# A change to a kernel

A Trainium2 kernel in raw Bass. Each change is traced through the code before it is run; then its result is given, and at the end why.

## The inputs

From the reference program:

~~~python
D_MODEL = 1024
BATCH = 1
SEQ = 256
DEPTH = 1
GLA_HEADS = 4
GLA_DK = D_MODEL // 16
GLA_DV = D_MODEL // 8
GLA_LOWRANK = 16
GLA_TAU = 16.0
GLA_CHUNK = 64
MOBA_HEADS = 4
MOBA_DH = 128
MOBA_BLOCK = 256
MOBA_TOPK = 3
MOBA_QCHUNK = 32
NUM_BUCKETS = 32
MAX_DISTANCE = 128
MAX_EXACT = NUM_BUCKETS // 2
D_FF = 2816
FFN_RES = 0.5
EPS = 1e-6
N_MOD = 9
GLA_QK_W = GLA_HEADS * GLA_DK
GLA_V_W = GLA_HEADS * GLA_DV
MOBA_W = MOBA_HEADS * MOBA_DH
IN_SIZES = (GLA_QK_W, GLA_QK_W, GLA_V_W, GLA_LOWRANK, GLA_V_W, MOBA_W, MOBA_W, MOBA_W, D_MODEL, D_MODEL)
IN_WIDTH = sum(IN_SIZES)
GDN_HEADS = 4
GDN_HEAD_DIM = 128
MLSTM_HEADS = 4
MLSTM_HEAD_DIM = 128
GDN_W = GDN_HEADS * GDN_HEAD_DIM
MLSTM_W = MLSTM_HEADS * MLSTM_HEAD_DIM
CONV_WIDTH = 4
GDN_CHUNK = 64
MLSTM_CHUNK = 64
PROJ_SIZES = (3 * GDN_W, GDN_W, GDN_HEADS, GDN_HEADS,
              2 * MLSTM_W, MLSTM_W, MLSTM_W, MLSTM_HEADS, MLSTM_HEADS)
PROJ_DIM = sum(PROJ_SIZES)
MEM_TOKENS = 256
XA_HEADS = 4
def setup_inputs(seed=0):
    out = dict(first_inputs(seed))
    for name, value in second_inputs(seed + 1).items():
        if name != "x":
            out[name + "_2"] = value
    return out
def setup_inputs(seed=0):
    import zlib
    import numpy as np
    out = dict(_drawn_inputs(seed))
    spreads = {}
    factors = {'b_ada': 4.973,
     'norm_ff1': 5.728,
     'norm_mix': 3.671,
     'b_gla_lr': 7.547,
     'gla_norm': 7.993,
     'rel_bias': 2.795,
     'norm_ff2': 5.901,
     'norm_mix_w_2': 6.364,
     'gdn_norm_w_2': 64.886,
     'mlstm_i_bias_2': 64.0,
     'mlstm_norm_w_2': 200.0,
     'norm_xa_w_2': 37.061,
     'norm_mem_w_2': 31.955,
     'norm_ffn_w_2': 200.0,
     'norm_final_w_2': 183.164}
    for name, (base, spread) in spreads.items():
        noise = np.random.default_rng([zlib.crc32(name.encode()), seed]).standard_normal(out[name].shape)
        drawn = base * np.exp(spread * noise) if base else spread * noise
        out[name] = __import__('jax').numpy.asarray(drawn.astype(out[name].dtype))
    for name, factor in factors.items():
        out[name] = (out[name] * factor).astype(out[name].dtype)
    return out
~~~

## The kernel

This version passes the check below. Parts that the changes do not touch are left out, as marked.

~~~python
import math
from contextlib import ExitStack
import numpy as np
import concourse.bass as bass
from concourse import mybir
F32 = mybir.dt.float32
F32R = mybir.dt.float32r
U32 = mybir.dt.uint32
ALU = mybir.AluOpType
ACT = mybir.ActivationFunctionType
AX = mybir.AxisListType.X
EPS = 1e-6
NEG = -1e30
SLOT = 1024
NRAW = 6
# ... lines 16 to 19 left out
C_SIZE = 640 + 1024 + 128
# ... lines 21 to 42 left out
    def mark(self, ins):
        ins.then_inc(self.sem, 1)
        self.n += 1
        return (self.sem, id(self.sem), self.n)
# ... lines 47 to 52 left out
    def mark(self, ins):
        ins.then_inc(self.sem, 16)
        self.n += 16
        return (self.sem, id(self.sem), self.n)
class Arena:
# ... lines 58 to 60 left out
    def alloc(self, name, n):
        n = (n + 7) // 8 * 8
        assert name not in self.used, name
        self.free_list.sort(key=lambda x: x[0])
        for i in range(len(self.free_list)):
            a0, end, toks, j = self.free_list[i][0], self.free_list[i][0], [], i
            while j < len(self.free_list) and self.free_list[j][0] == end and end - a0 < n:
                end = self.free_list[j][1]
                toks = toks + self.free_list[j][2]
                j += 1
            if end - a0 >= n:
                last = self.free_list[j - 1]
                del self.free_list[i:j]
                if end > a0 + n:
                    self.free_list.append((a0 + n, end, last[2]))
                self.used[name] = (a0, a0 + n)
                return self.t[:, a0:a0 + n], toks
        raise MemoryError(f"{name} {n}: {sorted(self.free_list, key=lambda x: x[0])} {self.used}")
    def free(self, name, *toks):
        a, b = self.used.pop(name)
        self.free_list.append((a, b, [t for t in toks if t is not None]))
class Banks:
    def __init__(self, ps):
        self.ps, self.avail, self.tok = ps, list(range(8)), {}
    def take(self, n=1):
        for i in range(len(self.avail)):
            b = self.avail[i]
            run = [b + k for k in range(n)]
            if all(x in self.avail for x in run):
                for x in run:
                    self.avail.remove(x)
                return b, [self.tok.get(x) for x in run]
# ... lines 93 to 95 left out
    def give(self, b, n, *toks):
        for x in range(b, b + n):
            self.tok[x] = list(toks)
# ... lines 99 to 105 left out
def program(nc, D, out, ctx, tap):
# ... lines 107 to 117 left out
    Ft = sb("Ft", [128, FSIZE])
    ps = ctx.enter_context(nc.psum_tensor("ps", [128, 4096], F32))
    V = Queue(nc.vector, sem("s_v"))
    A = Queue(nc.scalar, sem("s_a"))
    T = Queue(nc.tensor, sem("s_t"))
    P = Queue(nc.gpsimd, sem("s_p"))
    S = Queue(nc.sync, sem("s_s"))
    F = Arena(Ft, FSIZE)
    PB = Banks(ps)
    def load(name, dst, src, q=A, *toks):
        s = DmaSem(sem("d_" + name))
        return s.mark(q(*toks).dma_start(dst, src))
    cst, _ = F.alloc("cst", C_SIZE)
    t_cst = load("cst", cst[:, 0:C_SIZE], D["consts"])
    ident = cst[:, C_ID:C_ID + 128]
# ... lines 133 to 135 left out
    vec, _ = F.alloc("vec", 56)
    vecs = vec.rearrange("p (v k) -> p v k", v=7)
    t_vec = load("vec", vec, D["vecs"])
    cc, _ = F.alloc("cc", 8)
    t_cc = load("cc", cc, D["c"])
    bcol, _ = F.alloc("bcol", 72)
    t_bcol = load("bcol", bcol, D["b_ada_col"])
    bcol9 = bcol.rearrange("p (c k) -> p c k", c=9)
# ... lines 144 to 149 stand in the diff
    def ada(*chunks):
        return [("ada", D["w_ada"][c, k], c, k) for c in chunks for k in range(8)]
    def weave(main, side):
        res, j = [], 0
# ... lines 154 to 187 left out
    cact, _ = F.alloc("cact", 8)
# ... lines 189 to 197 left out
    def free_raw(j, *toks):
        raw_free[j % NRAW] = list(toks)
        freed_raw.add(j)
        pump_loads()
    def prep(j):
        kind = stream[j][0]
        src = raw[:, (j % NRAW) * SLOT:(j % NRAW + 1) * SLOT]
        if kind == "w":
# ... lines 206 to 208 left out
            t1 = A.mark(A(loaded[j], spl_free[p]).activation(hi, src, ACT.Copy))
            t2 = V.mark(V(loaded[j], spl_free[p], t1).tensor_tensor(lo, src, hi.bitcast(F32),
                                                                    ALU.subtract))
            spl_of[j] = (p, hi, lo, [t1, t2])
            free_raw(j, t2)
        elif kind == "ada":
            c, k = stream[j][2:]
            acc = accs[c % 2]
            if k == 0:
                assert c < 2 or c - 2 in ada_done
                t = V.mark(V(loaded[j], t_cact, acc_free[c % 2]).tensor_scalar(
                    acc, src, cact[:, 0:1], None, ALU.mult))
            else:
                t = V.mark(V(loaded[j], ada_tok[c][0]).scalar_tensor_tensor(
                    acc, src, cact[:, k:k + 1], acc, ALU.mult, ALU.add))
            ada_tok[c] = (t, k)
            free_raw(j, t)
        else:
            spl_of[j] = (None, src, None, [loaded[j]])
# ... lines 228 to 248 left out
    def release(slot, tok):
        j, p = slot[0], slot[1]
        if p is None:
            free_raw(j, tok)
        else:
            spl_free[p] = tok
    pump_loads()
    modc, _ = F.alloc("modc", 72)
    modc9 = modc.rearrange("p (c k) -> p c k", c=9)
    gain, _ = F.alloc("gain", 24)
    gain3 = gain.rearrange("p (c k) -> p c k", c=3)
    mod_tok, G, g_tok = {}, {}, {}
    def ada_finish(c):
        acc, ready = accs[c % 2], ada_tok[c][0]
        if c % 3 != 2:
# ... lines 264 to 270 left out
            t = V.mark(V(t, t_bcol).tensor_tensor(modc9[:, c, :], o[:, 0:8], bcol9[:, c, :], ALU.add))
            PB.give(b, 1, t)
            if c % 3 == 1:
                t = V.mark(V(t, t_vec).scalar_tensor_tensor(
                    gain3[:, c // 3, :], modc9[:, c, :], 1.0, vecs[:, (V_FF1, V_MIX, V_FF2)[c // 3], :],
                    ALU.add, ALU.mult))
            mod_tok[c] = t
        else:
            g, w0 = F.alloc(f"G{c // 3}", 1024)
            tb = load(f"bg{c}", g, bc(D["b_ada"][c:c + 1, :], [128, 1024]), P, w0)
# ... lines 281 to 287 left out
            t = V.mark(V(t, tb).tensor_tensor(g, o, g, ALU.add))
            PB.give(b, 2, t)
            if c != 5:
                t = V.mark(V(t).tensor_scalar(g, g, 0.5, None, ALU.mult))
            G[c // 3], g_tok[c // 3] = g, t
        ada_done.add(c)
    def ada_poll():
# ... lines 295 to 323 stand in the diff
        for q in range(4):
            b, w = PB.take()
# ... lines 326 to 334 stand in the diff
            for k in (kk, kk + 1):
                d, oo = u[:, (k - kk) * 256:(k - kk + 1) * 256], o[:, (k - kk) * 256:(k - kk + 1) * 256]
                g1, s1 = gcol[:, k:k + 1], None if scol is None else scol[:, k:k + 1]
                if q % 2:
                    tv = V.mark(V(t, ctok, reads[1]).tensor_scalar(
                        d, oo, g1, s1, ALU.mult, ALU.bypass if s1 is None else ALU.add))
                elif s1 is None:
                    tv = A.mark(A(t, ctok, reads[0]).activation(d, oo, ACT.Copy, scale=g1))
                else:
                    tv = A.mark(A(t, ctok, reads[0]).activation(d, oo, ACT.Identity, scale=g1, bias=s1))
            ta = tv
            PB.give(b, 1, ta, tv)
            ts = split_into(hi[:, q * 512:(q + 1) * 512], lo[:, q * 512:(q + 1) * 512], u, ta, tv, war)
# ... lines 348 to 358 stand in the diff
            a, b = w_hi[:, k * 128:(k + 1) * 128], w_lo[:, k * 128:(k + 1) * 128]
            x, y = x_hi[:, k * 256:(k + 1) * 256], x_lo[:, k * 256:(k + 1) * 256]
            T(wtok, ready[k], war).matmul(o, a, x, start=(k == 0), stop=False)
            T().matmul(o, a, y, start=False, stop=False)
# ... lines 363 to 373 left out
    def proj_col(x_hi, x_lo, ready, evac, n, war=None, after=None):
        for i in range(n):
# ... lines 376 to 380 left out
            if after:
                after()
    def proj_row(x_hi, x_lo, ready, evac, n, after=None):
        for i in range(n):
# ... lines 385 to 387 left out
            for part in range(4):
# ... lines 389 to 393 left out
                if after:
                    after()
# ... lines 396 to 398 left out
        def f(o, t):
            return A.mark(A(t, war).activation(dst, o, ACT.Copy, scale=scale))
        return f
    h_, _ = F.alloc("h", 2048)
# ... lines 403 to 421 stand in the diff
        ap, w = F.alloc(name, n)
        return ap, load(name, ap[:, 0:n], bc(src, [128, n]), P, w)
    mem_kv = {}
    def memory_kv():
# ... lines 426 to 436 left out
        for i in range(2):
            bs = [PB.take() for _ in range(2)]
# ... lines 439 to 448 left out
        mem_kv["tok"] = A.last
    def memory_norm():
        mem_, wm = F.alloc("mem", 2048)
        mem = mem_.rearrange("p (r n) -> p r n", r=2)
        t_mem = load("mem", mem, D["mem"].rearrange("(r p) n -> p r n", p=128), S, wm)
# ... lines 454 to 460 stand in the diff
        while which == 0 and len(ada_done) < 2:
            advance()
            ada_poll()
        ada_poll()
        ready = norm_cols(h, h_tok, gain3[:, g, :], modc9[:, c0, :], [mod_tok[c0], mod_tok[c0 + 1]],
                          name, uhi, ulo, T.last)
        accb, accw = [], []
        for _ in range(4):
# ... lines 469 to 491 left out
        for f in range(22):
# ... lines 493 to 498 left out
            ta = A.mark(A(t, sfree[f % 2]).activation(sg[f % 2][0], o[:, 0:256], ACT.Silu))
            tv = V.mark(V(t, ta, pfree[f % 2]).tensor_tensor(pr[f % 2][0], o[:, 256:512], sg[f % 2][0],
                                                             ALU.mult))
            sfree[f % 2] = tv
            PB.give(b, 1, ta, tv)
            p = f % 4
            hid[f] = split_into(mhi[:, p * 256:(p + 1) * 256], mlo[:, p * 256:(p + 1) * 256],
                                pr[f % 2][0], tv, hfree[p])
# ... lines 507 to 509 left out
            ada_poll()
        down(21)
        m_free = T.last
        ada_poll()
# ... lines 514 to 520 stand in the diff
                PB.give(accb[2 * n + r], 1, tr)
        F.free(f"G{g}", V.last)
        h_tok[0] = toks
# ... lines 524 to 538 stand in the diff
        sq, w = F.alloc("hn_sq" + name, n)
        st, w2 = F.alloc("hn_st" + name, 4 * n_heads)
# ... lines 541 to 550 stand in the diff
        F.free("hn_st" + name, t)
        return t
    def step(gens):
        while gens:
            g = gens.pop(0)
# ... lines 556 to 579 left out
    def make_bias():
# ... lines 581 to 585 left out
        toks = []
# ... lines 587 to 602 left out
        for r, base, off, n in ((0, 255, 0, 128), (1, 127, 128, 256)):
            src = bass.AP(skew.tensor, skew.offset + base, [(2047, 128), (512, 4), (1, n)])
            t2 = s2.mark(A(t, wb).dma_start(b4[:, :, off:off + n], src))
        for off in (0, 256):
            t3 = P.mark(P(t2).affine_select(out=b4[:, :, off:off + 128], in_=b4[:, :, off:off + 128],
# ... lines 608 to 610 left out
    def gla(st):
# ... lines 612 to 624 left out
        ta = A.mark(A(t, w1_).activation(e1, o, ACT.Abs))
        ta = A.mark(A(ta).activation(e1, e1, ACT.Exp, scale=-1.0))
        ta = A.mark(A(ta).activation(e1, e1, ACT.Ln, bias=1.0))
        tv = V.mark(V(t, ta, w).scalar_tensor_tensor(la, o, 0.0, e1, ALU.min, ALU.subtract))
        PB.give(b, 1, tv)
        F.free("e1", tv)
# ... lines 631 to 635 left out
        for d in range(2):
            for r in range(2):
                m = T(tv, t_cst, wb).matmul(o[:, d * 256:(d + 1) * 256], la3[:, r, d * 128:(d + 1) * 128],
# ... lines 639 to 644 left out
        ax_, wx = F.alloc("ax", 512)
        at = at_.rearrange("p (m i) -> p m i", m=8)
        t_at = P.mark(P(w).memset(at_, 0.0))
        yield
        def products(x, y, xt, mask):
# ... lines 650 to 658 left out
            t2 = V.mark(V(t, t_at, t_cst, V.last).copy_predicated(
# ... lines 660 to 664 left out
        _, t_last = products(gq, gk, [st["gq_tok"], st["gk_tok"]], mask8(ident))
# ... lines 666 to 713 left out
        toks = []
# ... lines 715 to 760 left out
    def moba(st):
        mq, mk, mv, b4, bt = st["mq"], st["mk"], st["mv"], st["bias"], st["bias_tok"]
        L_, w = F.alloc("L", 1536)
        L = L_.rearrange("p (h n) -> p h n", h=4)
# ... lines 765 to 783 left out
        for r in range(2):
            for hh in range(4):
                c = slice(128, 384) if r else slice(0, 128)
                k = r * 4 + hh
                ta = A.mark(A(t).activation(L[:, hh, c], L[:, hh, c], ACT.Exp, bias=sm[:, k:k + 1],
                                            accum_out=sm[:, 8 + k:9 + k]))
        t = V.mark(V(ta).reciprocal(sm[:, 16:24], sm[:, 8:16]))
        t1 = V.mark(V(t).tensor_tensor(L[:, :, 0:128], L[:, :, 0:128],
                                       bc(sm[:, 16:20].unsqueeze(2), [128, 4, 128]), ALU.mult))
        t2 = V.mark(V(t).tensor_tensor(L[:, :, 128:384], L[:, :, 128:384],
# ... lines 794 to 829 left out
    wlr, _ = F.alloc("wlr", 256)
    wlr_tok = load("wlr", wlr[0:16, :], D["w_gla_lr"])
    bgl, _ = F.alloc("bgl", 256)
# ... lines 833 to 836 left out
    def block1_mix():
        st = {}
        ada_poll()
        ready = norm_cols(h, h_tok[0], gain3[:, 1, :], modc9[:, 3, :], [mod_tok[3], mod_tok[4]],
                          "mix", uhi, ulo, T.last)
# ... lines 842 to 848 left out
        for r in range(2):
            m = T(t, t_cst, wb).transpose(o[0:16, r * 128:(r + 1) * 128], gr[:, r * 16:r * 16 + 16], ident)
# ... lines 851 to 855 left out
        gq, _, wq = view("gq", 2, 256)
        gk, _, wk = view("gk", 2, 256)
# ... lines 858 to 864 left out
        _, st["gv"], wv = view("gv", 2, 512)
# ... lines 866 to 873 left out
        for nm in ("mq", "mk"):
            _, st[nm], w = view(nm, 4, 256)
# ... lines 876 to 878 left out
            proj_col(uhi, ulo, ready, evm, 4, after=tick)
        _, st["mv"], wm_ = view("mv", 2, 512)
# ... lines 881 to 883 left out
        proj_row(uhi, ulo, ready, evmv, 1, after=tick)
        gens.append(moba(st))
        gog, gog3, w = view("gog", 2, 512)
        gn, tg = row_bc("gn", 128, D["gla_norm"])
# ... lines 888 to 891 left out
        proj_row(uhi, ulo, ready, evg, 1, after=tick)
        st["gog"], st["gog_raw"], st["gn"], st["gn_tok"] = gog, gg, gn, tg
# ... lines 894 to 899 left out
        proj_col(uhi, ulo, ready, evs, 16, after=tick)
# ... lines 901 to 908 left out
        free = [[wp, wg], [wp, wg]]
        mready, war = [], T.last
        for n in range(8):
# ... lines 912 to 914 left out
            for src, sl, c, rt in ((st["oaT"], sa, 0, st["oaT_tok"]), (st["obT"], sm_, 256, st["obT_tok"])):
                for k in range(4):
                    a = sl[2][:, (n % 2) * 512 + k * 128:(n % 2) * 512 + k * 128 + 128]
                    m = T(sl[4], rt, wb).matmul(PB.ap(b)[:, c:c + 256], a, src[:, k * 256:(k + 1) * 256],
# ... lines 919 to 924 left out
            tv = V.mark(V(half, t1, free[n % 2]).tensor_tensor(
# ... lines 926 to 928 left out
            tm = V.mark(V(tv).tensor_tensor(mrg[:, y:y + 256], pr[:, x:x + 256], pr[:, x + 256:x + 512],
                                            ALU.add))
            ts = split_into(mhi[:, n * 256:(n + 1) * 256], mlo[:, n * 256:(n + 1) * 256],
                            mrg[:, y:y + 256], tm, war)
            PB.give(b, 1, tv)
            free[n % 2] = ts
            mready.append(ts)
        F.free("sg", V.last)
        for nm in ("pr", "mrg"):
            F.free(nm, free[0], free[1])
# ... lines 939 to 945 stand in the diff
    def stage_cols(src, toks, name, hi, lo, war):
        ready = []
        uf, wu = F.alloc("uf_" + name, 1024)
        reads = [wu, wu]
        for q in range(4):
            b, w = PB.take()
            o = PB.ap(b)
            for k in range(2):
                for r in range(2):
                    m = T(w, toks, t_cst).transpose(
                        o[:, k * 256 + r * 128:k * 256 + r * 128 + 128],
                        src[:, r, (2 * q + k) * 128:(2 * q + k) * 128 + 128], ident)
            t = T.mark(m)
            u = uf[:, (q % 2) * 512:(q % 2) * 512 + 512]
            ta = A.mark(A(t, reads[q % 2]).activation(u, o, ACT.Copy))
            PB.give(b, 1, ta)
            ts = split_into(hi[:, q * 512:(q + 1) * 512], lo[:, q * 512:(q + 1) * 512], u, ta, war)
# ... lines 963 to 966 left out
    def scalars16(st, ready):
        b16, w = F.alloc("b16", 24)
        t0 = P.mark(P(w).memset(b16, 0.0))
        s = DmaSem(sem("d_b16"))
        for c, nm in ((0, "gdn_dt_bias_2"), (8, "mlstm_i_bias_2"), (12, "mlstm_f_bias_2"),
                      (16, "gdn_a_log_2")):
            tb = s.mark(P(t0).dma_start(b16[:, c:c + 4], bc(D[nm], [128, 4])))
# ... lines 974 to 979 left out
        t = V.mark(V(t, tb, w).tensor_tensor(X, o[:, 0:32].rearrange("p (r c) -> p r c", r=2),
                                             bc(b16[:, 0:16].unsqueeze(1), [128, 2, 16]), ALU.add))
        PB.give(b, 1, t)
        ta = A.mark(A(t, w2).activation(ln_, X_, ACT.Abs))
        ta = A.mark(A(ta).activation(ln_, ln_, ACT.Exp, scale=-1.0))
        te = A.mark(A(tb).activation(b16[:, 20:24], b16[:, 16:20], ACT.Exp))
        ta = A.mark(A(ta).activation(ln_, ln_, ACT.Ln, bias=1.0))
# ... lines 987 to 990 left out
        t1 = V.mark(V(ta, t, w3).scalar_tensor_tensor(la, x4(0), 0.0, l4(0), ALU.max, ALU.add))
        t1 = V.mark(V(t1, te).scalar_tensor_tensor(la, la, -1.0, bc(b16[:, 20:24].unsqueeze(2),
                                                                    [128, 4, 2]), ALU.mult, ALU.mult))
        t2 = V.mark(V(t).tensor_copy(li, x4(8)))
        t3 = V.mark(V(ta).scalar_tensor_tensor(lf, x4(12), 0.0, l4(12), ALU.min, ALU.subtract))
# ... lines 996 to 999 left out
        st.update(la=la, beta=beta, li=li, lf=lf, la_tok=t1, beta_tok=t4, li_tok=t2, lf_tok=t3,
# ... lines 1001 to 1006 left out
        T(t1, t_cst, wb).matmul(o[:, 0:8], causal, sc_[:, 0:8], start=True, stop=True)
# ... lines 1008 to 1014 left out
        tg = V.mark(V(t).tensor_copy(gc, g))
        t5 = V.mark(V(t, tg).tensor_tensor(kd, gl, gc, ALU.subtract))
        t6 = V.mark(V(t, w).tensor_copy(bm, bb.rearrange("p r h -> p h r")))
        PB.give(b, 1, t6)
        ta = A.mark(A(tg).activation(be, gc, ACT.Exp))
        tkd = A.mark(A(t5).activation(kd, kd, ACT.Exp))
        tbe = V.mark(V(ta, t4).tensor_tensor(be, be, beta, ALU.mult))
        tsj = V.mark(V(t6, t2).tensor_tensor(sj, li, bm, ALU.subtract))
        st.update(gc=gc, be=be, kd=kd, sj=sj, bm=bm, gc_tok=tg, be_tok=tbe, kd_tok=tkd, sj_tok=tsj,
                  bm_tok=t6)
    def conv_evac(tiles, dst, wt, wt_tok, wd, toks):
# ... lines 1026 to 1029 left out
        def f(i, o, t):
            p, c, q = pads[i % 2][0], cv[i % 2][0], tiles[i]
            t0 = A.mark(A(t, state_["pad"][i % 2]).activation(p[:, 3:259], o, ACT.Copy))
            tc = V.mark(V(t0, wt_tok, state_["cv"][i % 2]).tensor_scalar(
                c, p[:, 3:259], wt[:, q * 4 + 3:q * 4 + 4], None, ALU.mult))
            for k in (2, 1, 0):
                tc = V.mark(V(tc).scalar_tensor_tensor(c, p[:, k:k + 256], wt[:, q * 4 + k:q * 4 + k + 1],
                                                       c, ALU.mult, ALU.add))
            state_["pad"][i % 2] = tc
            ts = A.mark(A(tc, wd).activation(dst(i), c, ACT.Silu))
            state_["cv"][i % 2] = ts
            toks.append(ts)
            return t0
# ... lines 1043 to 1047 left out
    def bcast8(col8, tok, rhs, rtok):
        b, wb = PB.take(2)
        o = PB.ap(b, 2)
        for m_ in range(8):
            c = bc(col8[:, m_:m_ + 1], [128, 128])
            m = T(tok, rtok, wb).matmul(o[:, m_ * 128:(m_ + 1) * 128], c, rhs, start=True, stop=True)
# ... lines 1054 to 1059 left out
    def gdn(st):
        x, toks = st["gx"], st["gx_tok"]
        sc = st["sc"]
        sq, w = F.alloc("sq", 2048)
        t = A.mark(A(toks, w).activation(sq, x[:, 0:2048], ACT.Square))
# ... lines 1065 to 1067 left out
            m = T(t, t_ones, wb).matmul(o[:, m_:m_ + 1], sq[:, m_ * 128:(m_ + 1) * 128], onescol,
                                        start=True, stop=True)
        t = T.mark(m)
        F.free("sq", t)
# ... lines 1072 to 1079 stand in the diff
        for i in range(2):
            b, o, t = bcast8(rn[:, 32 + 8 * i:40 + 8 * i], tv, ident, t_cst)
            xs = x[:, i * 1024:(i + 1) * 1024]
            t = V.mark(V(t).tensor_tensor(xs, xs, o, ALU.mult))
            PB.give(b, 2, t)
            tn.append(t)
        F.free("rn", T.last)
# ... lines 1087 to 1089 left out
        b, o, t = bcast8(sc[:, 8:16], st["beta_tok"], ident, t_cst)
        tk = V.mark(V(t, tn[1], w).tensor_tensor(kb_, x[:, 1024:2048], o, ALU.mult))
        PB.give(b, 2, tk)
        yield
        b, o, t = bcast8(sc[:, 0:8], st["la_tok"], causal, t_cst)
        DT, w = F.alloc("DT", 1024)
        tv = V.mark(V(t, st["gc_tok"], w).tensor_tensor(m3(DT), m3(o), b8(sc[:, 32:40]), ALU.subtract))
        qd, w = F.alloc("qd", 512)
        eg = m3(o)[:, 1::2, :]
        tq = A.mark(A(t, tv, w).activation(qd.rearrange("p (h i) -> p h i", h=4), eg, ACT.Exp))
        PB.give(b, 2, tv, tq)
        tv = V.mark(V(tv).tensor_scalar(DT, DT, 0.0, None, ALU.min))
        td = A.mark(A(tv).activation(DT, DT, ACT.Exp))
        tq = V.mark(V(tq, tn[0]).tensor_tensor(qd.rearrange("p (h i) -> p h i", h=4),
# ... lines 1104 to 1109 left out
        for dst, ww, rhs, rt, mask in ((at, w, kb, tk, levels[:, 7, :]), (qk, w2, q, tn[0], causal)):
# ... lines 1111 to 1116 left out
            t = V.mark(V(t, td, ww).tensor_tensor(dst, o, DT, ALU.mult))
# ... lines 1118 to 1128 left out
        t0 = P.mark(P(w1_, t_cst).tensor_copy(m3(tm), mask8f(ident)))
        t1 = P.mark(P(w2_, t_cst).tensor_copy(m3(tt), mask8f(ident)))
        ttok = [[t0, t1], [t0, t1]]
        alfree = [al[0][1], al[1][1]]
        yfree = [wy, wy]
        for n, lv in enumerate(range(6, -1, -1)):
            a = al[n % 2][0]
            ta = P.mark(P(t_at, alfree[n % 2]).tensor_tensor(m3(a), m3(at), mask8f(levels[:, lv, :]),
                                                             ALU.mult))
            ty = []
            for hf in range(2):
                b, wb = PB.take()
                for j in range(4):
                    c = slice((hf * 4 + j) * 128, (hf * 4 + j + 1) * 128)
                    m = T(ta, ttok[hf], wb).matmul(PB.ap(b)[:, j * 128:(j + 1) * 128], a[:, c], tm[:, c],
# ... lines 1144 to 1150 left out
            for hf in range(2):
                new = []
                for which in range(2):
                    if which == 0 and lv == 0:
                        continue
                    b, wb = PB.take()
                    for j in range(4):
                        c = slice((hf * 4 + j) * 128, (hf * 4 + j + 1) * 128)
                        lhs, rhs = (tt[:, c], y[:, c]) if which == 0 else (y[:, c], tt[:, c])
# ... lines 1160 to 1162 left out
                    new.append((which, b, t))
                yfree[hf] = T.last
                res = []
                for which, b, t in new:
                    d = (tm, tt)[which][:, hf * 512:(hf + 1) * 512]
                    t2 = V.mark(V(t, new[-1][2], ttok[hf]).tensor_tensor(d, d, PB.ap(b), ALU.subtract))
                    PB.give(b, 1, t2)
                    res.append(t2)
                ttok[hf] = res
            yield
        for nm in ("gat", "al0", "al1", "gy", "tm"):
            F.free(nm, T.last, V.last, P.last)
# ... lines 1175 to 1179 left out
        for m_ in range(8):
            m = T(tn[1], wb).transpose(o[:, m_ * 128:(m_ + 1) * 128], k[:, m_, :], ident)
# ... lines 1182 to 1257 left out
    def mlstm(st):
        x, toks, mv, mvt = st["mx"], st["mx_tok"], st["mlv"], st["mlv_tok"]
# ... lines 1260 to 1274 left out
        E = E_.rearrange("p (h n) -> p h n", h=4)
# ... lines 1276 to 1288 left out
        for hh in range(4):
# ... lines 1290 to 1294 left out
            t2 = V.mark(V(tq, t).scalar_tensor_tensor(E[:, hh, :], o[:, 0:384], 128.0 ** -0.5,
# ... lines 1296 to 1300 left out
        bd, wd = PB.take()
        od = PB.ap(bd)
        bn = []
        for r in range(2):
            b, wb = PB.take()
            o = PB.ap(b)
            for hh in range(4):
# ... lines 1308 to 1313 left out
                for n, (l, j) in enumerate(parts):
                    m = T(wd, t_ones).matmul(od[:, r * 4 + hh:r * 4 + hh + 1], l, onescol,
# ... lines 1316 to 1328 left out
        t1 = V.mark(V(t, st["bm_tok"], w).tensor_tensor(r4(dn[:, 0:8]), r4(od[:, 8:16]), st["bm"],
                                                        ALU.add))
        ta = A.mark(A(t1).activation(dn[:, 8:16], dn[:, 0:8], ACT.Exp, scale=-1.0))
        t2 = A.mark(A(t, t1).activation(dn[:, 16:24], od[:, 0:8], ACT.Abs))
        PB.give(bd, 1, t2)
        t2 = V.mark(V(t2, ta).tensor_tensor(dn[:, 16:24], dn[:, 16:24], dn[:, 8:16], ALU.max))
        t2 = V.mark(V(t2).reciprocal(dn[:, 24:32], dn[:, 16:24]))
        mo, w = F.alloc("mh", 1024)
        res = []
        for r in range(2):
            b, tb = bn[r]
            tr = V.mark(V(t2, tb, w).tensor_tensor(
# ... lines 1341 to 1346 left out
    def block2_mix():
        st = {}
        wt, w = F.alloc("convw", 80)
        wt_tok = load("convw", wt, D["conv_w"], P, w)
        gn, tgn = row_bc("gdnn", 128, D["gdn_norm_w_2"])
        mn, tmn = row_bc("mln", 512, D["mlstm_norm_w_2"])
        ready = norm_cols(h, h_tok[0], vecs[:, V_MIX2, :], None, t_vec, "mix2", uhi, ulo, T.last)
# ... lines 1354 to 1372 left out
        proj_row(uhi, ulo, ready, evz, 1, after=tick)
# ... lines 1374 to 1378 left out
        proj_col(uhi, ulo, ready, f, 8, after=tick)
        done()
        F.free("convw", V.last)
        _, mlv, w3 = view("mlv", 2, 512)
# ... lines 1383 to 1387 left out
        proj_row(uhi, ulo, ready, evv, 1, after=tick)
# ... lines 1389 to 1394 left out
        proj_row(uhi, ulo, ready, evo, 1, after=tick)
        F.free("mln", *mg)
        gens.append(mlstm(st))
        for _ in memory_kv():
# ... lines 1399 to 1404 left out
        mix = mix_.rearrange("p (r n) -> p r n", r=2)
        go3 = st["go"].rearrange("p (r n) -> p r n", r=2)
        mh3 = st["mh"].rearrange("p (r n) -> p r n", r=2)
        toks = []
        for r in range(2):
            toks.append(head_norm(go3[:, r, :], st["go_tok"], 4, gz3[:, r, :], gg, mix[:, r, 0:512], w,
                                  f"a{r}"))
            toks.append(head_norm(mh3[:, r, :], st["mh_tok"], 4, mo3[:, r, :], mg, mix[:, r, 512:1024], w,
                                  f"b{r}"))
        for nm in ("go", "mh", "gz", "mo", "sc16", "bm16"):
# ... lines 1415 to 1421 stand in the diff
        ready = norm_cols(h, h_tok[0], vecs[:, V_XA, :], None, t_vec, "xa", uhi, ulo, T.last)
        kT, vR = mem_kv["k"], mem_kv["v"]
        q_, q, w = view("xq", 8, 256)
        tq = []
# ... lines 1426 to 1437 left out
        def scores(hh):
            b, wb = PB.take()
            o = PB.ap(b)
            for r in range(2):
                for d in range(2):
                    m = T(tq[2 * hh + d], mem_kv["tok"], wb).matmul(
# ... lines 1444 to 1450 left out
            for r in range(2):
                ta = A.mark(A(t1, wp).activation(p[:, hh, r, :], o3[:, r, :], ACT.Exp,
                                                 bias=sm[:, c + r:c + r + 1], scale=1.0 / 16.0,
                                                 accum_out=sm[:, 8 + c + r:9 + c + r]))
            PB.give(b, 1, ta)
            t2 = V.mark(V(ta).reciprocal(sm[:, 16 + c:18 + c], sm[:, 8 + c:10 + c]))
            hs[hh] = V.mark(V(t2).tensor_tensor(p[:, hh], p[:, hh],
                                                bc(sm[:, 16 + c:18 + c].unsqueeze(2), [128, 2, 256]),
                                                ALU.mult))
        def values(hh):
            b, wb = PB.take()
            o = PB.ap(b)
            for mm in range(2):
                for r in range(2):
                    m = T(hs[hh], wb).transpose(o[:, mm * 256 + r * 128:mm * 256 + r * 128 + 128],
                                                p[:, hh, r, mm * 128:(mm + 1) * 128], ident)
            t = T.mark(m)
            t = A.mark(A(t, wpt).activation(pt[:, hh].rearrange("p m i -> p (m i)"), o, ACT.Copy))
            PB.give(b, 1, t)
            b, wb = PB.take()
            o = PB.ap(b)
            for d in range(2):
                for mm in range(2):
                    m = T(t, wb).matmul(o[:, d * 256:(d + 1) * 256],
                                        vR[:, mm, hh * 256 + d * 128:hh * 256 + d * 128 + 128],
                                        pt[:, hh, mm, :], start=(mm == 0), stop=(mm == 1))
            t = T.mark(m)
            t = A.mark(A(t, wo_, hs.get("o")).activation(otmp, PB.ap(b), ACT.Copy))
            PB.give(b, 1, t)
            ts = split_into(mhi[:, hh * 512:(hh + 1) * 512], mlo[:, hh * 512:(hh + 1) * 512], otmp, t, war)
            hs["o"] = ts
            oready[2 * hh] = oready[2 * hh + 1] = ts
        for n in range(4):
# ... lines 1484 to 1490 left out
            if n:
                values(n - 1)
        values(3)
        for nm in ("xq", "xp", "xpt", "xsm"):
            F.free(nm, T.last, V.last)
# ... lines 1496 to 1502 stand in the diff
        NG = 12
        gw, tgw = row_bc("ffn_row", 1024, D["norm_ffn_w_row"])
        sk, w = F.alloc("subk", 2048)
        t_sk = load("subk", sk, D["sub_keys"], P, w)
        io, w = F.alloc("iota16", 16)
# ... lines 1508 to 1517 stand in the diff
            accb.append(PB.take())
        gb = [F.alloc(f"gb{i}", 1024) for i in range(NG)]
        gsem = [DmaSem(sem(f"gb{i}")) for i in range(NG)]
# ... lines 1521 to 1538 left out
        junk, jw = F.alloc("pjunk", 1024)
# ... lines 1540 to 1546 left out
        def top16(src, spare, val, idx, war_v, war_i, tok):
            t = V.mark(V(tok, war_v).max(val[:, 0:8], src))
            t = V.mark(V(t, war_i).max_index(idx[:, 0:8], val[:, 0:8], src))
            t = V.mark(V(t).match_replace(spare, val[:, 0:8], src, -3.0e38))
            t = V.mark(V(t).max(val[:, 8:16], spare))
            return V.mark(V(t).max_index(idx[:, 8:16], val[:, 8:16], spare))
        def route(hh):
# ... lines 1554 to 1581 left out
            t = V.mark(V(t1, fr["cand"]).tensor_tensor(
                c4, bc(tv4[:, 0].unsqueeze(3), [128, 2, 16, 16]),
                bc(tv4[:, 1].unsqueeze(2), [128, 2, 16, 16]), ALU.add))
# ... lines 1585 to 1601 left out
            for half in range(2):
# ... lines 1603 to 1606 left out
                t1 = V.mark(V(t, fr["wk"], t_io).tensor_tensor(
                    w2, bc(pf.unsqueeze(2), [128, 32, 16]), bc(io.unsqueeze(1), [128, 32, 16]),
                    ALU.is_equal))
                t1 = V.mark(V(t1).tensor_tensor(w4, w4, bc(nf.unsqueeze(2), [128, 2, 16, 16]), ALU.mult))
                res.append(V.mark(V(t1).tensor_reduce(pf, w2, AX, ALU.add)))
                yield
            fr["wk"] = res
            t = V.mark(V(res).scalar_tensor_tensor(ixf[:, 0:32], ixf[:, 0:32], 128.0, ixf[:, 32:64],
                                                   ALU.mult, ALU.add))
# ... lines 1616 to 1623 left out
            for r in range(2):
                t1 = A.mark(A(t, gtw).activation(g3[:, r, :], b3[:, r, :], ACT.Exp, bias=ng[:, r:r + 1],
                                                 accum_out=sm[:, 2 + r:3 + r]))
            fr["best"] = t1
            t1 = V.mark(V(t1).reciprocal(sm[:, 4:6], sm[:, 2:4]))
            t1 = V.mark(V(t1).tensor_tensor(g3, g3, bc(sm[:, 4:6].unsqueeze(2), [128, 2, 16]), ALU.mult))
            fr["sm"] = t1
            gate_tok[hh] = t1
        def gather(table, r, hh, s):
# ... lines 1633 to 1635 left out
            t = gsem[i].mark(P(id_tok[hh], gfree[i]).indirect_dma_start(
# ... lines 1637 to 1639 left out
        def use_v(hh, r, s, i, t):
# ... lines 1641 to 1643 left out
            td = A.mark(A(dot_tok[hh], dgfree[k], t_cst).activation(dg[k][0], ident, ACT.Copy,
                                                                    scale=wgt[:, c:c + 1]))
            first, last = hh == 0 and s == 0, hh == 7 and s == 15
            for n in range(2):
                b, wb = accb[r * 2 + n]
                m = T(td, t, wb).matmul(PB.ap(b), dg[k][0], gb[i][0][:, n * 512:(n + 1) * 512],
                                        start=first, stop=last)
            dgfree[k] = gfree[i] = T.mark(m)
        def use_u(hh, r, s, i, t):
            c = hh * 32 + r * 16 + s
            gfree[i] = V.mark(V(t, t_row, dw, jw, V.last).tensor_tensor_reduce(
                junk, gb[i][0], xn[:, r, :], 1.0, 0.0, ALU.mult, ALU.add, dots[:, c:c + 1]))
            return gfree[i]
        slots = [(r, s) for s in range(16) for r in range(2)]
        for _ in route(0):
            pass
        for hh in range(9):
            gen = route(hh + 1) if hh < 7 else None
            for n, (r, s) in enumerate(slots):
                if hh < 8:
                    i, t = gather("peer_u_2", r, hh, s)
                    td = use_u(hh, r, s, i, t)
# ... lines 1666 to 1670 left out
            if gen:
                for _ in gen:
                    pass
            if hh < 8:
                c = slice(hh * 32, (hh + 1) * 32)
                ta = A.mark(A(td, wgw).activation(wgt[:, c], dots[:, c], ACT.Gelu))
                dot_tok[hh] = V.mark(V(ta, gate_tok[hh]).tensor_tensor(wgt[:, c], wgt[:, c],
                                                                       gates[:, c], ALU.mult))
        toks = []
        for r in range(2):
            for n in range(2):
                hv = h[:, r, n * 512:(n + 1) * 512]
                b, _ = accb[r * 2 + n]
                t = V.mark(V(T.last, h_tok[0]).tensor_tensor(hv, hv, PB.ap(b), ALU.add))
                PB.give(b, 1, t)
                toks.append(t)
# ... lines 1687 to 1700 stand in the diff
    cross_attention()
    tapf("x3", h, h_tok[0])
    peer()
    final_rows("norm_final_w_2")
    so = DmaSem(sem("s_out"))
    t = so.mark(S(h_tok[0]).dma_start(out.rearrange("(r p) n -> p r n", p=128), h))
# ... lines 1707 to 1742 left out
def layout(x):
# ... lines 1744 to 1754 left out
    d = {
# ... lines 1756 to 1775 left out
        "norm_final": x["norm_final"][None], "norm_final_w_2": x["norm_final_w_2"][None],
# ... lines 1777 to 1792 left out
def kernel(**inputs):
# ... lines 1794 to 1797 left out
    D = {k: nc.dram_tensor(k, a.shape, F32, kind="ExternalInput").ap() for k, a in arrays.items()}
    D["skew"] = nc.dram_tensor("skew", [128, 2048], F32, kind="Internal").ap()
# ... lines 1800 to 1803 left out
~~~

## The check

Each version is built for the chip and then run in the instruction-level simulator with its race detector on. The run must end, and the outputs must be finite and agree with the reference within bounds. A version can fail by a data race, a semaphore race, a deadlock, NaN or inf, wrong values, a read of memory that it has not written, or a refusal by the build. The simulator fills memory that was never written with NaN and refuses most reads of bytes that still belong to an earlier tile.

## Change 1, to the kernel above

~~~diff
--- before.py
+++ after.py
@@ -144,6 +144,8 @@
     ones, _ = F.alloc("ones", 128)
     t_ones = V.mark(V().memset(ones, 1.0))
     onescol = ones[:, 0:1]
+    mhalf, _ = F.alloc("mhalf", 16)
+    P.mark(P().memset(mhalf, -0.5))
     stream = []
     def weights(name, n, kind="w", a=0):
         return [(kind, D[name][i]) for i in range(a, a + n)]
@@ -295,29 +297,36 @@
         for c in range(9):
             if c not in ada_done and ada_tok.get(c, (0, 0))[1] == 7:
                 ada_finish(c)
-    def rms(src, name, n, eps_tok):
-        st, w = F.alloc("rs_" + name, 8)
-        junk, wj = F.alloc("junk_" + name, 2 * n)
-        jv = junk.rearrange("p (r n) -> p r n", r=2)
-        t0 = A.mark(A(eps_tok, w, wj).activation(jv[:, 0, :], src[:, 0, :], ACT.Square,
-                                                 accum_out=st[:, 0:1]))
-        t1 = V.mark(V(eps_tok, w, wj).tensor_tensor_reduce(jv[:, 1, :], src[:, 1, :], src[:, 1, :], 1.0,
-                                                           0.0, ALU.mult, ALU.add, st[:, 1:2]))
-        t = V.mark(V(t0, t1).tensor_scalar(st[:, 2:4], st[:, 0:2], 1.0 / n, EPS, ALU.mult, ALU.add))
-        t = A.mark(A(t).activation(st[:, 4:6], st[:, 2:4], ACT.Sqrt))
-        t = V.mark(V(t).reciprocal(st[:, 6:8], st[:, 4:6]))
-        return st[:, 6:8], t, junk
+    squares = {}
+    def square(name, i, src, tok):
+        if name not in squares:
+            st, w = F.alloc("rs_" + name, 8)
+            junk, wj = F.alloc("junk_" + name, 512)
+            squares[name] = (st, junk, w, wj, {})
+        st, junk, w, wj, toks = squares[name]
+        toks[i] = A.mark(A(tok, w, wj, *toks.values()).activation(junk, src, ACT.Square, accum_out=st[:, i:i + 1]))
+        return toks[i]
+    def rms(src, name, src_tok):
+        for r in range(2):
+            for n in range(2):
+                if name not in squares or 2 * r + n not in squares[name][4]:
+                    square(name, 2 * r + n, src[:, r, n * 512:(n + 1) * 512], src_tok)
+        st, junk, _, _, toks = squares.pop(name)
+        F.free("junk_" + name, *toks.values())
+        t = V.mark(V(*toks.values()).tensor_tensor(st[:, 4:6], st[:, 0:4:2], st[:, 1:4:2], ALU.add))
+        t = V.mark(V(t).tensor_scalar(st[:, 4:6], st[:, 4:6], 1.0 / 1024, EPS, ALU.mult, ALU.add))
+        t = P.mark(P(t).tensor_tensor(st[:, 6:8], st[:, 4:6], mhalf[:, 0:2], ALU.pow))
+        return st[:, 6:8], t
     def split_into(hi, lo, src, *toks):
         t1 = A.mark(A(*toks).activation(hi, src, ACT.Copy))
         t2 = V.mark(V(t1, *toks).tensor_tensor(lo, src, hi.bitcast(F32), ALU.subtract))
         return [t1, t2]
     def norm_cols(src, src_tok, gcol, scol, ctok, name, hi, lo, war, want_row=None):
-        rs, t, junk = rms(src, name, 1024, src_tok)
-        xn = junk.rearrange("p (r n) -> p r n", r=2)
-        tx = []
-        for r in range(2):
-            tx.append(V.mark(V(t).tensor_scalar(xn[:, r, :], src[:, r, :], rs[:, r:r + 1], None,
-                                                ALU.mult)))
+        rs, t = rms(src, name, src_tok)
+        dgr_, wd = F.alloc("dgr_" + name, 256)
+        dgr = dgr_.rearrange("p (r n) -> p r n", r=2)
+        td = [V.mark(V(t, wd, t_cst).tensor_scalar(dgr[:, r, :], ident, rs[:, r:r + 1], None, ALU.mult))
+              for r in range(2)]
         uf, wu = F.alloc("uf_" + name, 1024)
         ready = []
         reads = [wu, wu]
@@ -326,9 +335,10 @@
             o = PB.ap(b)
             for k in range(2):
                 for r in range(2):
-                    m = T(w, tx[r], t_cst).transpose(
+                    m = T(w, td[r], src_tok).matmul(
                         o[:, k * 256 + r * 128:k * 256 + r * 128 + 128],
-                        xn[:, r, (2 * q + k) * 128:(2 * q + k) * 128 + 128], ident)
+                        src[:, r, (2 * q + k) * 128:(2 * q + k) * 128 + 128], dgr[:, r, :],
+                        start=True, stop=True)
             t = T.mark(m)
             u = uf[:, (q % 2) * 512:(q % 2) * 512 + 512]
             kk = 2 * q
@@ -348,11 +358,10 @@
             reads[q % 2] = ts
             ready += [ts, ts]
         F.free("uf_" + name, *reads[0], *reads[1])
-        if want_row is None:
-            F.free("junk_" + name, T.last)
-            F.free("rs_" + name, *tx)
-        else:
-            want_row(xn, tx)
+        F.free("dgr_" + name, T.last)
+        F.free("rs_" + name, V.last)
+        if want_row is not None:
+            want_row(rs, t)
         return ready
     def col_tile(o, w_hi, w_lo, x_hi, x_lo, ready, wtok, nk=8, war=None):
         for k in range(nk):
@@ -403,19 +412,21 @@
     h = h_.rearrange("p (r n) -> p r n", r=2)
     t_h = load("x", h, D["x"].rearrange("(r p) n -> p r n", p=128))
     h_tok = [t_h]
-    def residual(g, gtok):
+    def residual(g, gtok, norm):
         toks = []
         def f(i, r, o, t):
             hv = h[:, r, i * 512:(i + 1) * 512]
             if g is None:
                 t = V.mark(V(t, h_tok[0]).tensor_tensor(hv, o, hv, ALU.add))
                 toks.append(t)
+                square(norm, 2 * r + i, hv, t)
                 return t
             tmp, w = F.alloc("restmp", 512)
             t1 = V.mark(V(t, gtok, w).tensor_tensor(tmp, o, g[:, i * 512:(i + 1) * 512], ALU.mult))
             t2 = V.mark(V(t1, h_tok[0]).tensor_tensor(hv, hv, tmp, ALU.add))
             F.free("restmp", t2)
             toks.append(t2)
+            square(norm, 2 * r + i, hv, t2)
             return t1
         return f, toks
     def row_bc(name, n, src):
@@ -454,7 +465,7 @@
         mem_kv["ready"] = norm_cols(mem, t_mem, vecs[:, V_MEM, :], None, t_vec, "mem", mhi, mlo, T.last)
         F.free("mem", A.last, V.last)
     m_free = None
-    def ffn(which, name):
+    def ffn(which, name, after):
         nonlocal m_free
         g = which
         c0 = 3 * which
@@ -514,7 +525,7 @@
         for i in range(2):
             F.free(f"sg{i}", sfree[i])
             F.free(f"pr{i}", *pfree[i])
-        f, toks = residual(G[g], g_tok[g])
+        f, toks = residual(G[g], g_tok[g], after)
         for n in range(2):
             for r in range(2):
                 tr = f(n, r, PB.ap(accb[2 * n + r]), T.last)
@@ -524,15 +535,19 @@
     def tapf(name, ap, toks):
         if tap:
             tap(name, ap, S, toks)
-    def final_rows(name):
+    def final_rows(name, after=None):
         g, tg = row_bc("g_" + name, 1024, D[name])
-        rs, t, junk = rms(h, name, 1024, h_tok[0])
+        rs, t = rms(h, name, h_tok[0])
         toks = []
-        for r in range(2):
-            toks.append(V.mark(V(t, tg).scalar_tensor_tensor(h[:, r, :], h[:, r, :], rs[:, r:r + 1], g,
-                                                             ALU.mult, ALU.mult)))
-        for n in ("g_" + name, "rs_" + name, "junk_" + name):
-            F.free(n, *toks)
+        for n in range(2):
+            for r in range(2):
+                hv = h[:, r, n * 512:(n + 1) * 512]
+                toks.append(V.mark(V(t, tg).scalar_tensor_tensor(
+                    hv, hv, rs[:, r:r + 1], g[:, n * 512:(n + 1) * 512], ALU.mult, ALU.mult)))
+                if after:
+                    square(after, 2 * r + n, hv, toks[-1])
+        F.free("g_" + name, *toks)
+        F.free("rs_" + name, *toks)
         h_tok[0] = toks
     def head_norm(o, otok, n_heads, gate, gtok, dst, war, name):
         n = n_heads * 128
@@ -541,10 +556,9 @@
         v3 = lambda x: x.rearrange("p (h d) -> p h d", d=128)
         t = V.mark(V(otok, w).tensor_tensor(sq, o, o, ALU.mult))
         t = V.mark(V(t, w2).tensor_reduce(st[:, 0:n_heads], v3(sq), AX, ALU.add))
-        a, b, c = (st[:, k * n_heads:(k + 1) * n_heads] for k in (1, 2, 3))
+        a, c = (st[:, k * n_heads:(k + 1) * n_heads] for k in (1, 2))
         t = V.mark(V(t).tensor_scalar(a, st[:, 0:n_heads], 1.0 / 128, EPS, ALU.mult, ALU.add))
-        t = A.mark(A(t).activation(b, a, ACT.Sqrt))
-        t = V.mark(V(t).reciprocal(c, b))
+        t = P.mark(P(t).tensor_tensor(c, a, mhalf[:, 0:n_heads], ALU.pow))
         t = V.mark(V(t).tensor_tensor(v3(sq), v3(o), bc(c.unsqueeze(2), [128, n_heads, 128]), ALU.mult))
         t = V.mark(V(t, gtok, war).tensor_tensor(dst, sq, gate, ALU.mult))
         F.free("hn_sq" + name, t)
@@ -939,7 +953,7 @@
         F.free("oaT", T.last)
         F.free("obT", T.last)
         ada_poll()
-        f, toks = residual(G[1], g_tok[1])
+        f, toks = residual(G[1], g_tok[1], "ff2")
         proj_row(mhi, mlo, mready, f, 2)
         F.free("G1", V.last)
         h_tok[0] = toks
@@ -1072,8 +1086,7 @@
         rn, w = F.alloc("rn", 48)
         tv = V.mark(V(t, w).tensor_scalar(rn[:, 0:16], o[:, 0:16], EPS, None, ALU.add))
         PB.give(b, 1, tv)
-        ta = A.mark(A(tv).activation(rn[:, 16:32], rn[:, 0:16], ACT.Sqrt))
-        tv = V.mark(V(ta).reciprocal(rn[:, 32:48], rn[:, 16:32]))
+        tv = P.mark(P(tv).tensor_tensor(rn[:, 32:48], rn[:, 0:16], mhalf, ALU.pow))
         tv = V.mark(V(tv).tensor_scalar(rn[:, 32:40], rn[:, 32:40], 128.0 ** -0.5, None, ALU.mult))
         yield
         tn = []
@@ -1415,7 +1428,7 @@
             F.free(nm, *toks)
         mready = stage_cols(mix, toks, "mixed", mhi, mlo, T.last)
         F.free("mixed", T.last)
-        f, tk = residual(None, None)
+        f, tk = residual(None, None, "xa")
         proj_row(mhi, mlo, mready, f, 2)
         h_tok[0] = tk
     def cross_attention():
@@ -1496,7 +1509,7 @@
         F.free("xo", hs["o"])
         F.free("kT", T.last)
         F.free("vR", T.last)
-        f, tk = residual(None, None)
+        f, tk = residual(None, None, "ffn")
         proj_row(mhi, mlo, oready, f, 2)
         h_tok[0] = tk
     def peer():
@@ -1508,10 +1521,11 @@
         t_io = load("iota16", io, D["iota16"], P, w)
         hold = {}
         ready = norm_cols(h, h_tok[0], vecs[:, V_FFN, :], None, t_vec, "ffn", uhi, ulo, T.last,
-                          want_row=lambda xn, tx: hold.update(xn=xn, tx=tx))
-        xn = hold["xn"]
-        t_row = [V.mark(V(T.last, tgw, hold["tx"]).tensor_tensor(xn[:, r, :], xn[:, r, :], gw, ALU.mult))
-                 for r in range(2)]
+                          want_row=lambda rs, t: hold.update(rs=rs, t=t))
+        xn_, wx = F.alloc("xn", 2048)
+        xn = xn_.rearrange("p (r n) -> p r n", r=2)
+        t_row = [V.mark(V(wx, tgw, hold["t"]).scalar_tensor_tensor(
+            xn[:, r, :], h[:, r, :], hold["rs"][:, r:r + 1], gw, ALU.mult, ALU.mult)) for r in range(2)]
         F.free("ffn_row", *t_row)
         accb = []
         for _ in range(4):
@@ -1687,14 +1701,14 @@
         for i in range(NG):
             F.free(f"gb{i}", gfree[i])
         h_tok[0] = toks
-    ffn(0, "ff1")
+    ffn(0, "ff1", "mix")
     tapf("h1", h, h_tok[0])
     block1_mix()
     tapf("h2", h, h_tok[0])
-    ffn(2, "ff2")
+    ffn(2, "ff2", "norm_final")
     for i in range(2):
         F.free(f"acc{i}", acc_free[i])
-    final_rows("norm_final")
+    final_rows("norm_final", "mix2")
     tapf("x1", h, h_tok[0])
     block2_mix()
     tapf("x2", h, h_tok[0])
~~~

### Trace

**Step 1. The hunks in order.**
- `mhalf`: 16 columns of `F`, filled with -0.5 on gpsimd; `s_p` goes up by 1 and the token is discarded.
- `rms`: replaced by `square` (four half-row sums into `st[:, 0:4]`, junk of 512) and a gpsimd power into `st[:, 6:8]`.
- `norm_cols`: the scaled copy `xn` is replaced by two scaled identities `dgr`; the transposes become matmuls of `src` with `dgr`.
- Frees: `junk_` inside `rms`, then `dgr_` and `rs_`, then `want_row(rs, t)`.
- `residual`, `ffn`, `final_rows`: new name arguments, with squares taken as each half row is written.
- `head_norm` and `gdn`: Sqrt and reciprocal become a gpsimd power.
- `peer`: a new `xn` of 2048 columns, built from `h`, `rs` and `gw`.
- The call sites pass "mix", "ff2", "norm_final", "mix2", "xa" and "ffn".

**Step 2. Indices of the squares.** `residual` calls `square(norm, 2 * r + i, hv, t)`, with `hv` the half `i` of row group `r`. Columns 0 and 1 belong to r=0, columns 2 and 3 to r=1. The sum `st[:, 0:4:2]` plus `st[:, 1:4:2]` gives 0+1 and 2+3, shape [128, 2]. The scale 1/1024 matches two halves of 512. For "ff1", "mem" and "norm_final_w_2" nothing has been squared in advance, so the double loop in `rms` fills all four. Every name is popped before it could be reused.

**Step 3. Does the shared junk race with itself?** Each square waits on `*toks.values()`, so the second waits on the first, and the fourth on three. The arena's tokens `w` and `wj` are waited on as well. If junk lands where `restmp` was, `wj` carries `t2`. This closes in `A(tok, w, wj, *toks.values())`.

**Step 4. The matmul that replaces the transpose.** `src` is stationary and `dgr[:, r, :]` is moving. The result at [m, n] is the sum over p of src[p, m] times dgr[p, n], which is src[n, m] times rs[n]. That is the scaled transpose. Each bank receives four 128-column outputs, each with `start=True, stop=True`. The Trainium skill's PSUM page says `first_mm` clears bits over the bank and not data, and no output here is accumulated onto later, so earlier quarters keep their values. The matmul waits on `w`, `td[r]` and `src_tok`; `td` waits on `t_cst` and `wd`.

**Step 5. The tensor engine now reads `h` and `mem` themselves.** `F.free("mem", A.last, V.last)` names no tensor token. The last evacuation waits on `t`, the last matmul's token, and the closing subtract waits on that evacuation, so `V.last` implies it. For `h`, the next writes are residual adds that wait on much later tensor tokens. In `final_rows`, the in-place scaling waits on `t`, which follows every scalar-engine square through the vector sum. The "mix2" squares wait on `toks[-1]`. These accesses are ordered.

**Step 6. Where `rs_ffn` is freed.** `F.free("rs_" + name, V.last)` comes before `want_row(rs, t)`, and `peer` then allocates `xn` before reading `hold["rs"]`. Could `xn` cover those 8 columns? `rs_ffn` was placed first-fit at the start of the lowest hole, say a. If that hole has at least 1544 columns, junk goes to a+8 and `ffn_row` to a+520, and `ffn_row` is still held. The merged hole then has 520 columns, too few for 2048. A smaller hole is too small too, as far as its neighbours stay held. So `xn` does not land there by the printed allocations.

Later small tenants may get those columns with a token older than `t_row`. Their allocations stand in left-out lines (1521 to 1546), so that stays possible but unproven.

**Step 7. The power instructions' data operands.** In `rms` the gpsimd instruction waits on `t`, the vector scaling. In `head_norm` it waits on the vector scaling of `a`, and `c` lies inside `st`, whose `w2` the reduce waited on. In `gdn` it waits on `tv`, and `rn` has 48 columns. All operands are SBUF, and shapes are 2, 4, 8 and 16 columns against `mhalf`. Whether gpsimd takes `pow` in a two-tensor instruction the Trainium skill does not say. Arguments are positive after `EPS`, so no NaN comes from a negative base.

**Step 8. Who orders `mhalf`?** Its only writer is `P.mark(P().memset(mhalf, -0.5))`. The token, `s_p` at 1, is stored nowhere. The first reader is the "ff1" norm:
`t = P.mark(P(t).tensor_tensor(st[:, 6:8], st[:, 4:6], mhalf[:, 0:2], ALU.pow))`.
The wait is on a vector token. That token follows another vector operation, four scalar squares and the load of x. None of the printed links waits on `s_p`.

Does queue order suffice? The Trainium skill's GPSIMD page says completion gates only whatever waits on the instruction's semaphore and does not hold back the next Pool instruction. It describes stale data where a different core wrote the partitions; here core k writes and reads its own 16, so silicon may well return -0.5. The formal order is still missing. This kernel waits within one engine everywhere else: `V.last` in `use_u` for a repeated write of `junk`, and `*toks.values()` in `square`. Such waits would be needless if queue order counted.

**Step 9. Later readers.** If the first power is the second gpsimd mark, `td` waits for `s_p` at 2, which includes the memset. Later gpsimd powers wait on vector tokens after that, so they inherit the order. Only the earliest power is exposed. A hidden wait on a gpsimd token, or an automatic wait in `Queue.__call__`, could cover it; those lines are left out.

**Step 10. Space.** The square junk shrinks from 2048 to 512 and `dgr` adds 256; `xn` takes the 2048 that junk held before in `peer`. Growth elsewhere is 16 columns.

**Step 11. Weighing.** Arithmetic, indices and the new reads of `h` hold. The first fault met is the read of `mhalf` by the first power, with no printed wait after its memset; second is the early free of `rs_ffn`, possible only. The forecast is a data race report on `mhalf`, with a pass as the alternative if same-engine order on gpsimd is credited.

Verdict before the run: it fails with a data race (chance of passing: 45 in 100).

### Result

The version failed with a data race.

~~~text
RaceCondition: Single-core race (core 0)
READ(Ft) without proper synchronization with prior op WRITE(Ft) which is Pool instruction #5, but this READ is only synchronized with Pool instructions through #4.
Prior Instruction I-54 :  PL Memset out=[dt.float32@Ft_set+2056:[[29952, 128], [1, 16]]] mode=Const constant=3204448256  update:S[s_p]++1
Current Instruction I-184 :  PL TensorTensor wait:S[s_v]>=22 out=[dt.float32@Ft_set+6790:[[29952, 128], [1, 2]]] in=[dt.float32@Ft_set+6788:[[29952, 128], [1, 2]], dt.float32@Ft_set+2056:[[29952, 128], [1, 2]]] op=AluOpType.pow  update:S[s_p]++1
~~~

## Trying a fix

Step 8 found this fault. I-54 is the `mhalf` memset, Pool instruction #5; I-184, the power in `rms`, waits only for `s_v` at 22 and is ordered through Pool #4. The discarded `s_p` token must be kept and waited on by all three power sites.

~~~diff
--- before.py
+++ after.py
@@ -146,5 +146,5 @@
     onescol = ones[:, 0:1]
     mhalf, _ = F.alloc("mhalf", 16)
-    P.mark(P().memset(mhalf, -0.5))
+    t_mhalf = P.mark(P().memset(mhalf, -0.5))
     stream = []
     def weights(name, n, kind="w", a=0):
@@ -316,5 +316,5 @@
         t = V.mark(V(*toks.values()).tensor_tensor(st[:, 4:6], st[:, 0:4:2], st[:, 1:4:2], ALU.add))
         t = V.mark(V(t).tensor_scalar(st[:, 4:6], st[:, 4:6], 1.0 / 1024, EPS, ALU.mult, ALU.add))
-        t = P.mark(P(t).tensor_tensor(st[:, 6:8], st[:, 4:6], mhalf[:, 0:2], ALU.pow))
+        t = P.mark(P(t, t_mhalf).tensor_tensor(st[:, 6:8], st[:, 4:6], mhalf[:, 0:2], ALU.pow))
         return st[:, 6:8], t
     def split_into(hi, lo, src, *toks):
@@ -559,5 +559,5 @@
         a, c = (st[:, k * n_heads:(k + 1) * n_heads] for k in (1, 2))
         t = V.mark(V(t).tensor_scalar(a, st[:, 0:n_heads], 1.0 / 128, EPS, ALU.mult, ALU.add))
-        t = P.mark(P(t).tensor_tensor(c, a, mhalf[:, 0:n_heads], ALU.pow))
+        t = P.mark(P(t, t_mhalf).tensor_tensor(c, a, mhalf[:, 0:n_heads], ALU.pow))
         t = V.mark(V(t).tensor_tensor(v3(sq), v3(o), bc(c.unsqueeze(2), [128, n_heads, 128]), ALU.mult))
         t = V.mark(V(t, gtok, war).tensor_tensor(dst, sq, gate, ALU.mult))
@@ -1087,5 +1087,5 @@
         tv = V.mark(V(t, w).tensor_scalar(rn[:, 0:16], o[:, 0:16], EPS, None, ALU.add))
         PB.give(b, 1, tv)
-        tv = P.mark(P(tv).tensor_tensor(rn[:, 32:48], rn[:, 0:16], mhalf, ALU.pow))
+        tv = P.mark(P(tv, t_mhalf).tensor_tensor(rn[:, 32:48], rn[:, 0:16], mhalf, ALU.pow))
         tv = V.mark(V(tv).tensor_scalar(rn[:, 32:40], rn[:, 32:40], 128.0 ** -0.5, None, ALU.mult))
         yield
~~~

Each power now waits for the memset's completion, which orders the constant before every reader. The memset needs nothing from those powers, so no cycle of waits arises, and no allocation or semaphore count changes. The first race may have hidden another: `rs_ffn` is freed before `t_row` reads it, and a later small tenant could overwrite it. That tenant is unproven, so a pass is more likely. Chance of passing: 80 in 100.

The patched version passed the check.

The run confirms that the kept token removes the reported race and that no other failure showed in the check; it was not run on a chip. The patch cures the fault and keeps the change whole. The cause's "waited on by all three power sites" is more than the message shows, which names only the power in `rms`. The waits in `head_norm` and `gdn` were not tested alone, and Step 9's inheritance would make them redundant.

## Why change 1 failed

The rule that decides the case comes from the message: a later place on the same Pool queue does not order a read after a write. Before the change the root and the reciprocal read no constant tile, so there was no fill to order for them. The root and reciprocal ran on the scalar and vector engines, and each waited on the token of the instruction that made its operand.

On a chip the harm is unclear. The Trainium skill's GPSIMD page names stale reads where a different core wrote the partitions. Here both operands span 128 partitions from the same start, so each core reads what it wrote itself, and many instructions lie between.

The trace in hindsight. Step 8 decided it. Its aside that `s_p` is "at 1" after the memset is not settled: the message counts Pool instructions and not the semaphore's value, and lines before the memset are left out. The argument does not need that number. Its claim that the kernel "waits within one engine everywhere else" is too wide: `T().matmul(o, a, y, start=False, stop=False)` accumulates onto the previous matmul's output with no wait. Step 10's "Growth elsewhere is 16 columns" leaves out a longer hold: where squares are taken in advance, the 8 columns of `rs_` and the 512 of `junk_` are now held from the first square until the norm. The space sufficed, since the patched version passed.

The failing run settles the doubt about a hidden wait in the left-out `Queue.__call__`: none covered this read. The patched version passes, so `pow` on gpsimd is accepted by the build and the outputs agree with the reference within bounds. Step 6's early free of `rs_ffn` also stands in the patched version, and the check reported nothing there.

To carry over. When one gpsimd instruction writes a tile and a later one reads it, follow the writer's token to the reader's wait, directly or through another engine's wait; sharing the queue is not an order for this checker.
